# A change to a kernel

A Trainium2 kernel in raw Bass. Each change is traced through the code before it is run; then its result is given, and at the end why.

## The inputs

From the reference program:

~~~python
D_MODEL = 1024
BATCH = 1
SEQ = 256
DEPTH = 1
PLE_DIM = 256
HEAD_DIM = 64
NSA_HEADS = 8
NSA_KV_GROUPS = 2
NSA_GROUP_SIZE = NSA_HEADS // NSA_KV_GROUPS
NSA_CMP_LEN = 32
NSA_CMP_STRIDE = 16
NSA_SLC_BLOCK = 64
NSA_SLC_TOPK = 16
NSA_LOCAL_BLOCKS = 2
NSA_WINDOW = 512
DSA_HEADS = 8
IDX_HEADS = 8
IDX_DIM = 32
DSA_TOPK_MAX = 256
Q_BLOCK = 128
REL_BUCKETS = 32
REL_MAX_EXACT = 16
REL_MAX_DIST = 128
N_EXPERTS = 32
TOP_K = 4
D_FF = 1024
SWIGLU_LIMIT = 7.0
SWIGLU_ALPHA = 1.702
MOE_ROWS = 256
EPS = 1e-6
NEG_INF = -1e30
NSA_W = NSA_HEADS * HEAD_DIM
DSA_W = DSA_HEADS * HEAD_DIM
IN_SPLITS = (NSA_W, 6 * NSA_KV_GROUPS * HEAD_DIM, 3 * NSA_HEADS, DSA_W, DSA_W, DSA_W,
             IDX_HEADS * IDX_DIM, IDX_DIM, IDX_HEADS, D_MODEL, D_MODEL)
D_IN = sum(IN_SPLITS)
kernel_name = "hybrid_nsa_dsa_moe_block"
_drawn_inputs = setup_inputs
def setup_inputs(seed: int = 0) -> dict:
    key = jax.random.key(seed)
    ks = jax.random.split(key, 32)
    f32 = jnp.float32
    def nrm(k, shape, fan_in):
        return jax.random.normal(k, shape, f32) * (fan_in ** -0.5)
    def gain(k, shape):
        return 1.0 + 0.1 * jax.random.normal(k, shape, f32)
    L, dh = DEPTH, HEAD_DIM
    return {
        "x": jax.random.normal(ks[0], (BATCH, SEQ, D_MODEL), f32),
        "p": jax.random.normal(ks[1], (DEPTH, BATCH, SEQ, PLE_DIM), f32),
        "w_in": nrm(ks[2], (L, D_MODEL, D_IN), D_MODEL),
        "g_mix": gain(ks[3], (L, D_MODEL)),
        "g_q_nsa": gain(ks[4], (L, dh)),
        "g_k_nsa": gain(ks[5], (L, dh)),
        "g_q_dsa": gain(ks[6], (L, dh)),
        "g_k_dsa": gain(ks[7], (L, dh)),
        "pe_ck": 0.5 * jax.random.normal(ks[8], (L, NSA_CMP_LEN, dh), f32),
        "w_ck1": nrm(ks[9], (L, NSA_CMP_LEN, dh, dh), NSA_CMP_LEN * dh),
        "w_ck2": nrm(ks[10], (L, dh, dh), dh),
        "pe_cv": 0.5 * jax.random.normal(ks[11], (L, NSA_CMP_LEN, dh), f32),
        "w_cv1": nrm(ks[12], (L, NSA_CMP_LEN, dh, dh), NSA_CMP_LEN * dh),
        "w_cv2": nrm(ks[13], (L, dh, dh), dh),
        "w_branch_a": nrm(ks[14], (L, NSA_W, D_MODEL), NSA_W),
        "w_branch_b": nrm(ks[15], (L, DSA_W, D_MODEL), DSA_W),
        "w_out": nrm(ks[16], (L, D_MODEL, D_MODEL), D_MODEL),
        "rel_bias": 0.5 * jax.random.normal(ks[17], (REL_BUCKETS, NSA_HEADS + DSA_HEADS), f32),
        "g_ffn": gain(ks[18], (L, D_MODEL)),
        "w_router": nrm(ks[19], (L, D_MODEL, N_EXPERTS), D_MODEL),
        "b_router": 0.01 * jax.random.normal(ks[20], (L, N_EXPERTS), f32),
        "w_e1": nrm(ks[21], (L, N_EXPERTS, D_MODEL, 2 * D_FF), D_MODEL),
        "b_e1": 0.01 * jax.random.normal(ks[22], (L, N_EXPERTS, 2 * D_FF), f32),
        "w_e2": nrm(ks[23], (L, N_EXPERTS, D_FF, D_MODEL), D_FF),
        "b_e2": 0.01 * jax.random.normal(ks[24], (L, N_EXPERTS, D_MODEL), f32),
        "g_ple": gain(ks[25], (L, D_MODEL)),
        "w_ple": nrm(ks[26], (L, PLE_DIM, D_MODEL), PLE_DIM),
        "w_ple_gate": nrm(ks[27], (L, D_MODEL, D_MODEL), D_MODEL),
    }
def setup_inputs(seed=0):
    import zlib
    import numpy as np
    out = dict(_drawn_inputs(seed))
    spreads = {}
    factors = {'b_router': 2.967, 'b_e1': 8.0, 'b_e2': 8.0, 'g_ple': 3.34}
    for name, (base, spread) in spreads.items():
        noise = np.random.default_rng([zlib.crc32(name.encode()), seed]).standard_normal(out[name].shape)
        drawn = base * np.exp(spread * noise) if base else spread * noise
        out[name] = __import__('jax').numpy.asarray(drawn.astype(out[name].dtype))
    for name, factor in factors.items():
        out[name] = (out[name] * factor).astype(out[name].dtype)
    return out
~~~

## The kernel

This version passes the check below. Parts that the changes do not touch are left out, as marked.

~~~python
import math
from contextlib import ExitStack
import numpy as np
import concourse.bass as bass
from concourse import mybir
F32 = mybir.dt.float32
BF16 = mybir.dt.bfloat16
I32 = mybir.dt.int32
ALU = mybir.AluOpType
ACT = mybir.ActivationFunctionType
AX = mybir.AxisListType
P = 128
SEQ, DM = 256, 1024
TT = SEQ // P
KT = DM // P
# ... lines 16 to 22 left out
NE, TOPK, DFF = 32, 4, 1024
LIMIT, ALPHA = 7.0, 1.702
EPS = 1e-6
NEG = -1e30
BLOCKED, TAKEN = -3e38, -3.4e38
PLE = 256
# ... lines 29 to 34 stand in the diff
O_NQ, O_KV, O_NG, O_DQ, O_DK, O_DV, O_IQ, O_IK, O_IW, O_GA = 0, 512, 1280, 1304, 1816, 2328, 2840, 3096, 3128, 3136
ZW = O_GA
CHUNKS = [(O_IQ, O_GA - O_IQ), (O_DQ, 512), (O_DK, 512), (O_NQ, 512), (O_KV, 512), (O_KV + 512, O_DQ - O_KV - 512),
          (O_DV, 512), (O_GA, 512), (O_GA + 512, 512), (O_GA + 1024, 512), (O_GA + 1536, 512)]
NZ = len(CHUNKS)
C_IX, C_DQ, C_DK, C_NQ, C_N1, C_N2, C_DV, C_G = range(8)
ORDER = ["T:G", "T:X0", "T:X1", "T:X2", "T:X3", "Z0", "ER", "Z1", "T:IX0", "T:IX1", "Z2", "I", "T:DQ0", "T:DQ1", "Z3",
# ... lines 42 to 48 left out
TJOBS = [x for x in ORDER if x.startswith("T:")]
# ... lines 50 to 54 left out
NT = len(TJOBS)
# ... lines 56 to 66 left out
def block_kernel(nc, io, out):
    ctx = ExitStack()
    with ctx:
        def sb(name, words):
            return ctx.enter_context(nc.sbuf_tensor(name, [P, words], F32))
        def sem(name):
            return ctx.enter_context(nc.semaphore(name))
        ring = sb("ring", PIECES * 4096)
        wbuf = sb("wbuf", 4 * 4096)
# ... lines 76 to 78 left out
        oT = sb("oT", 2 * 4 * SEQ)
        misc = sb("misc", 2000)
        ps = [ctx.enter_context(nc.psum_tensor(f"ps{b}", [P, 512], F32)) for b in range(8)]
# ... lines 82 to 97 left out
        def bc(ap, n):
            return ap.unsqueeze(len(ap.shape)).to_broadcast(list(ap.shape) + [n])
        def bm(ap, n):
            s = list(ap.shape)
            return ap.unsqueeze(1).to_broadcast([s[0], n] + s[1:])
        m = Take(misc)
        const_all = misc[:, 0:544]
        ident, tri, ones, iota1 = m(128), m(128), m(128), m(2, 64)
        idmod = m(NE)
        gT = m(24)
        gqk = m(4, DH)
# ... lines 109 to 119 stand in the diff
        w = Take(ring)
        z = w(TT, ZW)
        bias = w(16, SEQ)
        xn = ring[:, 22528:24576].rearrange("p (t d) -> p t d", t=TT)
        sq = ring[:, 21504:22528].rearrange("p (t d) -> p t d", t=TT)
        ikZ, rl = xn[:, 0, :].rearrange("p (a b) -> p a b", a=4), xn[:, 1, :].rearrange("p (a b) -> p a b", a=2)
        qaT, qdT = w(4, SEQ), w(4, SEQ)
# ... lines 127 to 163 left out
        hTv = hT[:, :].rearrange("p (k t) -> p k t", k=KT)
# ... lines 165 to 169 left out
        wo = wbuf[:, 8192:16384].rearrange("p (k n) -> p k n", k=KT)
        merged, mtmp = xn, sq
        wple_g = wbuf[:, 0:8192].rearrange("p (k n) -> p k n", k=KT)
        wple = wbuf[:, 8192:10240].rearrange("p (k n) -> p k n", k=2)
        v = Take(wbuf, 10240)
        xeT = v(KT, SLOTS)
        gc, sg, lin, act, actT, oe = v(512), v(512), v(512), v(512), v(4, P), v(512)
# ... lines 177 to 188 stand in the diff
        xn3, sgate = xn, sq
        ring3 = ring[:, :].rearrange("p (i n) -> p i n", i=PIECES)
        ERW = 384
        er_dram = nc.dram_tensor("rel_rows", [16, ERW], F32).ap()
        er_rep = nc.dram_tensor("rel_rows_repeated", [16, P, ERW], F32).ap()
        ld_const, ld_x, ld_small, ld_tab, ld_ck = sem("ld_const"), sem("ld_x"), sem("ld_small"), sem("ld_tab"), sem("ld_ck")
        ld_w = [sem(f"ld_w{i}") for i in range(4)]
        ld_wab, ld_wo, ld_bias, st_er, st_rep, ld_route, ld_b1, ld_be2, ld_p, ld_ple, ld_ple_gate = (
            sem(n) for n in ("ld_wab", "ld_wo", "ld_bias", "st_er", "st_rep", "ld_route", "ld_b1", "ld_be2", "ld_p", "ld_ple", "ld_ple_gate"))
        piece = [sem(f"piece{i}") for i in range(PIECES)]
        gates_ready, zeroed, x_sq, x_rs, t_ps, t_ev, z_ps, z_ev = (
            sem(n) for n in ("gates_ready", "zeroed", "x_sq", "x_rs", "t_ps", "t_ev", "z_ps", "z_ev"))
        ikrep_ready, i_ps, i_rl, i_used, score_cut, selm_ready = (
            sem(n) for n in ("ikrep_ready", "i_ps", "i_rl", "i_used", "score_cut", "selm_ready"))
        n_var, n_rs, qn_ready = sem("n_var"), sem("n_rs"), sem("qn_ready")
        er_ps, er_sb = sem("er_ps"), sem("er_sb")
        zb_ready, h_ps, h_exp, hid_ready, kc_ps, kc_copied, v4_ready, kcn_ready = (
            sem(n) for n in ("zb_ready", "h_ps", "h_exp", "hid_ready", "kc_ps", "kc_copied", "v4_ready", "kcn_ready"))
        c_log, c_exp, c_ready = sem("c_log"), sem("c_exp"), sem("c_ready")
        s_ps, s_log, s_exp, s_prob, bd_ready, o_ps, o_ev = (
# ... lines 209 to 217 stand in the diff
                self.eng, self.s, self.n = eng, s, 0
            def __call__(self, ins):
                self.n += 1
                ins.then_inc(self.s, 1)
                self.eng.wait_ge(self.s, self.n)
        NORMS = [("dq", O_DQ, 8, 2, DH ** -0.5), ("dk", O_DK, 8, 3, 1.0), ("nq", O_NQ, 8, 0, DH ** -0.5),
                 ("ks", O_KV + 256, 2, 1, 1.0), ("kw", O_KV + 512, 2, 1, 1.0)]
        NORM_CHUNK = [C_DQ, C_DK, C_NQ, C_N1, C_N2]
        def expert_sems(tag):
# ... lines 227 to 237 stand in the diff
            else:
                eng.dma_start(ring3[:, i, :].rearrange("p (r n) -> p r n", r=RUN2), w2[e, i - UP]).then_inc(signal[i], 16)
        def rows_of(k):
            at = (k // RUN) * RUN * P + k % RUN
            return slice(at, at + RUN * P - RUN + 1, RUN)
        def expert_pe(te, a):
            s, col = a["s"], a["col"]
            mm, tr = nc.tensor.matmul, nc.tensor.transpose
            G, Lb, O, T = ps[0], ps[1], ps[2], ps[3]
# ... lines 247 to 253 left out
            def scatter():
                for t in range(TT):
                    for n in range(2):
                        h = slice(n * SLOTS, (n + 1) * SLOTS)
                        l = mm(ps[4 + 2 * t + n][:, :], wST[h, t * P:(t + 1) * P], oe[h, :], start=False, stop=False, skip_group_check=True)
# ... lines 259 to 265 stand in the diff
                    mm((G, Lb)[n // 2][(n % 2) * SLOTS:(n % 2 + 1) * SLOTS, :], sel, b1p[:, n * 512:(n + 1) * 512], start=True, stop=False)
                for i in range(UP):
                    te.wait_ge(a["piece"][i], it * 16 + 16)
                    for r in range(RUN):
                        k = RUN * i + r
                        for n in range(4):
                            l = mm((G, Lb)[n // 2][(n % 2) * SLOTS:(n % 2 + 1) * SLOTS, :], xeT[:, k, :],
                                   ring3[:, i, r * 2 * DFF + n * 512:r * 2 * DFF + (n + 1) * 512], start=False, stop=k == KT - 1)
                    l.then_inc(s["pieces_used"], 1)
                te.wait_ge(s["out_ready"], it + 1)
                te.wait_ge(s["wst_ready"], it + 1)
                scatter()
                te.wait_ge(s["ws_ready"], it + 1)
                for t in range(TT):
                    l = tr(T[:, t * P:(t + 1) * P], wS[:, t, :], ident)
                l.then_inc(s["wst_ps"], 1)
                te.wait_ge(s["s_ready"], it + 2)
                gather()
                te.wait_ge(s["wst_ready"], it + 2)
                te.wait_ge(s["act_ready"], it + 1)
# ... lines 286 to 288 left out
                te.wait_ge(s["at_ready"], it + 1)
                te.wait_ge(s["xe_ready"], it + 2)
                for i in range(UP, PIECES):
                    te.wait_ge(a["piece"][i], it * 16 + 16)
                    for r in range(RUN2):
                        h = i - UP
                        for n in range(2):
# ... lines 296 to 315 stand in the diff
            def one_hot(c):
                for t in range(TT):
                    l = d.tensor_scalar(S[:, t, :], i1, rank[:, t, c], None, ALU.is_equal)
# ... lines 319 to 330 stand in the diff
                else:
                    e = bass.ds(it % NE, 1)
                d.tensor_copy(sel, idmod[0:96, e].to_broadcast([96, SLOTS])).then_inc(s["sel_ready"], 1)
                one_hot(bass.ds(it + (col + 1), 1))
                for t in range(TT):
                    l = d.tensor_scalar(wS[:, t, :], iota1.rearrange("p a b -> p (a b)"), rank[:, t, bass.ds(it + col, 1)],
                                        Wt[:, t, bass.ds(it + col, 1)], ALU.is_equal, ALU.mult)
                l.then_inc(s["ws_ready"], 1)
                ve.wait_ge(s["pieces_used"], it * PIECES + UP)
                d.tensor_scalar(gc, ps[0][:, :], LIMIT, None, ALU.min).then_inc(s["gc_ready"], 1)
                d.tensor_scalar(lin, ps[1][:, :], LIMIT, -LIMIT, ALU.min, ALU.max).then_inc(s["lin_ready"], 1)
                ve.wait_ge(s["gc_ready"], it + 1)
                ve.wait_ge(s["lin_ready"], it + 1)
                d.scalar_tensor_tensor(lin, lin, 1.0, gc, ALU.add, ALU.mult).then_inc(s["glu_ready"], 1)
                ve.wait_ge(s["glu_ready"], it + 1)
                ve.wait_ge(s["sig_ready"], it + 1)
                d.tensor_tensor(act, lin, sg, ALU.mult).then_inc(s["act_ready"], 1)
                ve.wait_ge(s["xe_ps"], it + 2)
                take_rows()
        with nc.Block() as block:
            @block.sync
            def _(sp):
                sp.dma_start(x[:, :, :], io["x"][0].rearrange("(t p) d -> p t d", p=P)).then_inc(ld_x, 16)
                w_in = io["w_in"][0].rearrange("(k p) n -> p k n", p=P)
                for c, (o, n) in enumerate(CHUNKS):
# ... lines 356 to 364 left out
                    if c == 1:
                        sp.dma_start(tab[0:BUCKETS, :], io["rel_bias"]).then_inc(ld_tab, 16)
                        sp.dma_start(tab[BUCKETS:BUCKETS + 1, :], io["negrow"]).then_inc(ld_tab, 16)
                        sp.dma_start(onehot, io["onehot"]).then_inc(ld_tab, 16)
                        for i, n in enumerate(("g_q_nsa", "g_k_nsa", "g_q_dsa", "g_k_dsa")):
                            sp.dma_start(gqk[:, i, :], io[n].to_broadcast([P, DH])).then_inc(ld_small, 16)
                        for i, n in enumerate(("pe_ck", "pe_cv")):
                            sp.dma_start(pe_in[:, i, :], io[n][0].rearrange("(l q) d -> l (q d)", q=2)).then_inc(ld_small, 16)
                        for i, n in enumerate(("w_ck2", "w_cv2")):
                            sp.dma_start(ck2w[:, i, :], io[n][0]).then_inc(ld_small, 16)
                        sp.dma_start(wr.rearrange("p (q r) n -> p q r n", r=RUN), io["w_router"][0].rearrange("(q p r) n -> p q r n", p=P, r=RUN)).then_inc(ld_route, 16)
                        sp.dma_start(br, io["b_router"].to_broadcast([P, NE])).then_inc(ld_route, 16)
                    if c == 2:
                        for a, name in enumerate(("w_ck1", "w_cv1")):
                            sp.dma_start(wck1[:, a], io[name][0].rearrange("(l q) d e -> (q d) l e", q=2)).then_inc(ld_ck, 16)
                sp.wait_ge(z_ps, 2 * (NZ - 2))
                for g in range(2):
                    sp.dma_start(wa[g * DH:(g + 1) * DH], io["w_branch_a"][0].rearrange("(g j d) n -> g d j n", g=2, j=4)[g]).then_inc(ld_wab, 16)
                sp.dma_start(wb[:, :, :], io["w_branch_b"][0].rearrange("(j p) n -> p j n", p=P)).then_inc(ld_wab, 16)
                sp.wait_ge(z_ps, 2 * NZ)
                sp.dma_start(wo[:, :, :], io["w_out"][0].rearrange("(k p) n -> p k n", p=P)).then_inc(ld_wo, 16)
                sp.wait_ge(o_ev, NITEM)
                for i in range(4):
                    load(sp, 0, i, piece)
                sp.wait_ge(pr_used, 4)
                for q in range(3):
# ... lines 391 to 406 stand in the diff
                        load(sp, e, i, piece)
            @block.gpsimd
            def _(pool):
                ch = Chain(pool, pool_ch)
                g = nc.gpsimd
                ch(g.memset(half, -0.5))
# ... lines 413 to 421 left out
                def rsqrt(dst, src, scale, done):
                    ch(g.tensor_scalar(dst, src, scale, EPS, ALU.mult, ALU.add))
                    n = src.shape
                    e = half[0:n[0], 0:int(np.prod(n[1:]))]
                    if len(n) == 3:
                        e = e.rearrange("p (a b) -> p a b", a=n[1])
                    g.tensor_tensor(dst, dst, e, ALU.pow).then_inc(done, 1)
# ... lines 429 to 435 left out
                pool.dma_start(er_rep, er_dram.unsqueeze(1).to_broadcast([16, P, ERW])).then_inc(st_rep, 16)
                for n in range(2):
                    pool.wait_ge(n_var, n + 1)
                    rsqrt(v16, r16, 1.0 / DH, n_rs)
                    if n == 0:
                        pool.wait_ge(st_rep, 16)
                        pool.dma_start(bias, bass.AP(tensor=er_rep.tensor, offset=P - 1,
                                                     ap=[[ERW - 1, P], [P * ERW, 16], [1, SEQ]])).then_inc(ld_bias, 16)
# ... lines 444 to 454 left out
                pool.wait_ge(t_ps, TJOBS.index("T:R1") + 1)
                for u in range(8):
# ... lines 457 to 461 left out
                    g.tensor_tensor(Bd[u % 2][:, :, 0:n], bias[:, 8 + 2 * j:10 + 2 * j, o:o + n], bm(selm[:, t, 0:n], 2),
                                    ALU.add).then_inc(bd_ready, 1)
                    if u == 7:
                        pool.wait_ge(n_var, 6)
# ... lines 466 to 472 stand in the diff
                cst = io["consts"]
                sc.dma_start(const_all, cst).then_inc(ld_const, 16)
                for i, n in enumerate(("g_mix", "g_ple")):
                    sc.dma_start(grow[i * 8:(i + 1) * 8, :], io[n][0].rearrange("(k p) -> k p", p=P)).then_inc(ld_const, 16)
                sc.dma_start(gffn, io["g_ffn"][0].rearrange("(q c) -> q c", c=RUN * P)).then_inc(ld_const, 16)
                def tjob(name):
                    n = TJOBS.index(name)
                    b = ps[4 + n % 2]
                    sc.wait_ge(t_ps, n + 1)
# ... lines 482 to 484 left out
                    if kind == "G":
                        a.copy(gT, b[:, 0:24]).then_inc(t_ev, 1)
                        sc.wait_ge(t_ev, n + 1)
                    elif kind == "X":
# ... lines 489 to 491 left out
                        l.then_inc(t_ev, 1)
                    elif kind == "IX":
# ... lines 494 to 497 left out
                        l.then_inc(t_ev, 1)
                    elif kind in ("DQ", "NQ"):
                        q = qdT if kind == "DQ" else qaT
                        a.copy(q[:, :, tc], b[:, :].rearrange("p (j t) -> p j t", j=4)).then_inc(t_ev, 1)
                    elif kind == "DK":
                        v4 = b[:, :].rearrange("p (j t) -> p j t", j=4)
                        a.copy(kZd[0:DH, :, 0, tc], v4[0:DH])
                        a.copy(kZd[DH:P, :, 1, tc], v4[DH:P]).then_inc(t_ev, 1)
# ... lines 506 to 565 left out
                def evac_p(u):
# ... lines 567 to 571 left out
                    a.copy(PT[:, u % 2, 0:2 * nb, :], ps[4 + n % 2][:, 0:2 * nb * P].rearrange("p (a t) -> p a t", t=P)).then_inc(t_ev, 1)
                def evac_o(u):
# ... lines 574 to 578 left out
                    a.copy(oTv[:, 1 if i < 8 else 0, j, t * P:(t + 1) * P], ps[6 + i % 2][:, 0:P]).then_inc(o_ev, 1)
                def late_copies(u):
                    for c, t, k in LATE_OF[u]:
                        if k == KT - 1:
# ... lines 583 to 585 left out
                            a.activation(gates[:, t, o:o + 512], ps[t][:, :], ACT.Copy, scale=rs[:, t:t + 1]).then_inc(z_ev, 1)
                for u in range(STEPS):
# ... lines 588 to 591 left out
                    if u == C_SOFT:
                        for t in range(TT):
                            n = CMP_SEEN[t]
                            sc.wait_ge(c_log, t + 1)
                            a.activation(cL[:, t, :, 0:n], cL[:, t, :, 0:n], ACT.Exp).then_inc(c_exp, 1)
                    if u >= 1:
                        late_copies(u - 1)
                    if 3 <= u < NU + 3:
                        evac_p(u - 3)
                        if u - 3 == C_AFTER:
                            tjob("T:C0")
                            tjob("T:C1")
                    if u >= 4:
                        evac_o(u - 4)
                late_copies(STEPS - 1)
# ... lines 607 to 651 stand in the diff
                d = nc.vector
                ch = Chain(ve, dve_ch)
                ve.wait_ge(ld_x, 16)
                for t in range(TT):
# ... lines 656 to 661 stand in the diff
                    src = z[:, :, o:o + h * DH]
                    ch(d.tensor_tensor(sq[:, :, 0:h * DH], src, src, ALU.mult))
                    d.tensor_reduce(r16[:, :, 0:h], sq[:, :, 0:h * DH].rearrange("p t (h e) -> p t h e", h=h), AX.X, ALU.add).then_inc(n_var, 1)
                def norm_mul(n, at):
# ... lines 666 to 698 left out
                for i in range(6):
                    ve.wait_ge(i_rl, i + 1)
                    if i < 4:
                        parts = [(1, 4 * (i // 2) + 2 * (i % 2) + r, rl[:, i % 2, r * SEQ:(r + 1) * SEQ], SEQ) for r in range(2)]
                    else:
                        parts = [(0, 4 * (i - 4) + r, rl[:, i % 2, r * P:(r + 1) * P], P) for r in range(4)]
# ... lines 705 to 775 left out
                for u in range(NU + 2):
# ... lines 777 to 822 left out
                    if u == KEYS_AT:
# ... lines 824 to 828 left out
                        d.tensor_reduce(ckr[0:NCMP, 2:4], kcq[0:NCMP], AX.X, ALU.add).then_inc(n_var, 1)
                    if u == NORMED_AT:
                        ve.wait_ge(n_rs, 6)
                        ch(d.tensor_tensor(kcq[0:NCMP], kc, bc(ckr[0:NCMP, 0:2], DH), ALU.mult))
                        d.tensor_tensor(kcs[0:NCMP], kcq[0:NCMP], bm(gqk[0:NCMP, 1, :], 2), ALU.mult).then_inc(kcn_ready, 1)
# ... lines 834 to 837 left out
                for i in range(4):
# ... lines 839 to 843 left out
                    d.tensor_tensor(merged[:, t, n:n + 512], mtmp[:, 0, :], mtmp[:, 1, :], ALU.add).then_inc(pr_used, 1)
# ... lines 845 to 847 left out
                for i, lo in enumerate((NE, 2 * NE, 2 * NE)):
                    hi = lo + NE
                    ch(d.tensor_tensor(b1f[lo:hi], b1f[lo:hi], b1p[lo:hi], ALU.subtract))
                    l = d.tensor_copy(b1p[lo:hi], b1f[lo:hi])
# ... lines 852 to 905 stand in the diff
                mm, tr = nc.tensor.matmul, nc.tensor.transpose
                te.wait_ge(ld_const, 16 * 4)
                def tbank(n):
                    if n >= 2:
                        te.wait_ge(t_ev, n - 1)
                    return ps[4 + n % 2]
# ... lines 912 to 1080 left out
                def half_rows(src, n, at, cols):
                    b = tbank(NT + at)
                    t, k0 = n // 2, 4 * (n % 2)
                    for i in range(4):
                        l = tr(b[:, i * P:(i + 1) * P], src[:, t, cols(k0 + i)], ident)
                    l.then_inc(t_ps, 1)
# ... lines 1087 to 1089 left out
                def w_out(i):
                    t, n = i // 2, (i % 2) * 512
                    te.wait_ge(t_ev, NT + 2 * t + 2)
                    te.wait_ge(pr_used, 3 + t)
                    for k in range(KT):
                        l = mm(ps[i][:, :], hTv[:, k, t * P:(t + 1) * P], wo[:, k, n:n + 512], start=k == 0, stop=k == KT - 1)
                    l.then_inc(wo_ps, 1)
# ... lines 1097 to 1107 stand in the diff
                merged_rows(0)
                merged_rows(1)
                branch(3)
                merged_rows(2)
                te.wait_ge(ld_wo, 16)
                w_out(0)
                merged_rows(3)
# ... lines 1115 to 1163 stand in the diff
                return eng.If(eng.value_load(cmaxi[0:1, 0:1], min_val=0, max_val=SEQ) > SLOTS)
            @block.sync
            def _(sp):
                with some(sp):
                    for i in range(PIECES):
                        load(sp, 0, i, rest["piece"])
                    with sp.Fori(1, rest["visits"]) as it:
                        for i in range(PIECES):
                            sp.wait_ge(rest["s"]["pieces_used"], it * PIECES - PIECES + (i + 1))
# ... lines 1173 to 1185 left out
        x3_ready, p_sq, p_rs, p_ps, p_ev, g_ps, g_sig, g_used, o_ready, st_out = (
            sem(n) for n in ("x3_ready", "p_sq", "p_rs", "p_ps", "p_ev", "g_ps", "g_sig", "g_used", "o_ready", "st_out"))
        with nc.Block() as block:
            @block.gpsimd
            def _(pool):
                g = nc.gpsimd
                pool.wait_ge(p_sq, 1)
                g.tensor_scalar(rs, ssx, 1.0 / DM, EPS, ALU.mult, ALU.add).then_inc(p_rs, 1)
                pool.wait_ge(p_rs, 1)
                g.tensor_tensor(rs, rs, half[:, 0:2], ALU.pow).then_inc(p_rs, 1)
# ... lines 1196 to 1228 left out
            def _(te):
                mm, tr = nc.tensor.matmul, nc.tensor.transpose
# ... lines 1231 to 1274 left out
def kernel(**inputs):
# ... lines 1276 to 1280 left out
    io = {n: nc.dram_tensor(f"in_{n}", a.shape, mybir.dt.from_np(a.dtype), kind="ExternalInput").ap() for n, a in arrays.items()}
# ... lines 1282 to 1285 left out
~~~

## The check

Each version is built for the chip and then run in the instruction-level simulator with its race detector on. The run must end, and the outputs must be finite and agree with the reference within bounds. A version can fail by a data race, a semaphore race, a deadlock, NaN or inf, wrong values, a read of memory that it has not written, or a refusal by the build. The simulator fills memory that was never written with NaN and refuses most reads of bytes that still belong to an earlier tile. The race detector takes semaphore waits and drains, with what follows from them, as order. Queue order serves between TensorE's matmuls and transposes, except in the row-tile case below; on another engine it does not order a compute instruction's write after an earlier compute instruction's read, whatever the distance. It also counts as data races, when nothing orders them, two engines on one PSUM bank and 32-partition quadrant, reads included; two matmuls from different row tiles of one tiling mode into one bank and quadrant; and two Pool instructions in which different Q7 cores both read or both write the same 16 partitions, the cores being counted from each operand's start partition. A wait on an engine's compute instruction covers its earlier compute instructions. Most reads of SBUF or PSUM bytes last written under another tensor's name are refused, padding included.

## Change 1, to the kernel above

~~~diff
--- before.py
+++ after.py
@@ -29,6 +29,7 @@
 SLOTS = 64
 ROUNDS = SEQ // SLOTS
 PIECES = 6
+PLE_AFTER = 12
 UP = 4
 RUN = 2
 RUN2 = 4
@@ -109,11 +110,11 @@
         wr, br = m(KT, NE), m(NE)
         rs, ssx = m(2), m(2)
         half = m(64)
-        Mt = m(TT, NE)
-        top8, e4, lg, eq = m(TT, 8), m(TT, TOPK), m(TT, NE), m(TT, TOPK, NE)
-        idx8 = m(TT, 8, dt=mybir.dt.uint32)
-        idxf = m(TT, 8)
-        sm2, cnt, cmax = m(TT, 2), m(NE), m(1)
+        Mt, lgx, ex = m(TT, NE), m(TT, NE), m(TT, NE)
+        Mb = m(TT, NE, dt=BF16)
+        tri_ones = m(2, P, dt=BF16)
+        top8, lg = m(TT, 8), m(TT, NE)
+        sm2, cmax = m(TT, 2), m(1)
         cmaxi = m(1, dt=I32)
         sel = m(SLOTS, parts=96, dt=BF16)
         S = m(TT, SLOTS, dt=BF16)
@@ -177,12 +178,11 @@
         wS, wST = v(TT, P), v(TT * P)
         rank = v(TT, ROUNDS * NE + 1)
         Wt = v(TT, ROUNDS * NE)
-        be2, WT = oT[0:NE, 1024:2048], v(SEQ, parts=NE)
         hp = gat[:, 0:3072].bitcast(BF16).rearrange("p (q t d) -> p q t d", q=3, t=TT)
         b1p = gat[0:96, 3072:4096].bitcast(BF16)
         b1f = oT[0:96, :]
-        xh = [wbuf[:, 0:DM], wbuf[:, 11264:12288]]
-        xr = [wbuf[:, DM:2 * DM], wbuf[:, 13312:14336]]
+        xr = [wbuf[:, 0:DM], wbuf[:, DM:2 * DM]]
+        xT = [hTv[:, :, 0:P], wbuf[:, 2 * DM:3 * DM].rearrange("p (k t) -> p k t", k=KT)]
         pin, pT = oT[:, 0:512].rearrange("p (t d) -> p t d", t=TT), oT[:, 512:1024].rearrange("p (k t) -> p k t", k=2)
         pl = hT[:, :].rearrange("p (t d) -> p t d", t=TT)
         x3T = ring[:, 0:KT * SEQ].rearrange("p (k t) -> p k t", k=KT)
@@ -209,9 +209,9 @@
             sem(n) for n in ("s_ps", "s_log", "s_exp", "s_prob", "bd_ready", "o_ps", "o_ev"))
         pr_ps, pr_used, mg_ready, wo_ps, x2_ready, f_sq, f_rs = (
             sem(n) for n in ("pr_ps", "pr_used", "mg_ready", "wo_ps", "x2_ready", "f_sq", "f_rs"))
-        rt_ps, lg_ready, rt_exp, m_ready, rk_ps, rank_ready, wt_ready, y_init, hp_ready, b1_ready, ranks_taken, xr_ready, dup_ready = (
-            sem(n) for n in ("rt_ps", "lg_ready", "rt_exp", "m_ready", "rk_ps", "rank_ready", "wt_ready", "y_init",
-                             "hp_ready", "b1_ready", "ranks_taken", "xr_ready", "dup_ready"))
+        rt_ps, lg_ready, rt_exp, m_ready, rk_ps, wr_ready, wt_ready, y_init, hp_ready, b1_ready, ranks_taken, xr_ready, dup_ready, h0_ready, oe_zero = (
+            sem(n) for n in ("rt_ps", "lg_ready", "rt_exp", "m_ready", "rk_ps", "wr_ready", "wt_ready", "y_init",
+                             "hp_ready", "b1_ready", "ranks_taken", "xr_ready", "dup_ready", "h0_ready", "oe_zero"))
         dve_ch, pool_ch, act_ch = sem("dve_chain"), sem("pool_chain"), sem("act_chain")
         class Chain:
             def __init__(self, eng, s):
@@ -227,11 +227,11 @@
             names = ("pieces_used", "s_ready", "sel_ready", "xe_ps", "xe_ready", "gc_ready", "lin_ready", "glu_ready", "sig_ready",
                      "act_ready", "at_ps", "at_ready", "wst_ps", "ws_ready", "wst_ready", "out_ready")
             return {n: sem(f"{n}_{tag}") for n in names}
-        y_done, pl_ps, pl_ev = sem("y_done"), sem("pl_ps"), sem("pl_ev")
+        y_done, pl_ps, pl_ev, pt_ps, pt_ev = (sem(n) for n in ("y_done", "pl_ps", "pl_ev", "pt_ps", "pt_ev"))
         w1 = io["w_e1"][0].rearrange("e (q p r) n -> e q p r n", p=P, r=RUN)
         w2 = io["w_e2"][0].rearrange("e (h p r) n -> e h p r n", p=P, r=RUN2)
-        first = dict(s=expert_sems("a"), piece=piece, col=0, visits=NE)
-        rest = dict(s=expert_sems("b"), piece=[sem(f"piece_b{i}") for i in range(PIECES)], col=NE, visits=(ROUNDS - 1) * NE)
+        first = dict(s=expert_sems("a"), piece=piece, col=0, visits=NE, pre=1)
+        rest = dict(s=expert_sems("b"), piece=[sem(f"piece_b{i}") for i in range(PIECES)], col=NE, visits=(ROUNDS - 1) * NE, pre=0)
         def load(eng, e, i, signal):
             if i < UP:
                 eng.dma_start(ring3[:, i, :].rearrange("p (r n) -> p r n", r=RUN), w1[e, i]).then_inc(signal[i], 16)
@@ -259,7 +259,12 @@
                 return l
             te.wait_ge(s["s_ready"], 1)
             gather()
-            with te.Fori(0, a["visits"]) as it:
+            if a is first:
+                te.wait_ge(wt_ready, 1)
+                for t in range(TT):
+                    l = tr(T[:, t * P:(t + 1) * P], Wt[:, t, :], ident)
+                l.then_inc(s["wst_ps"], 1)
+            def visit(it):
                 te.wait_ge(s["sel_ready"], it + 1)
                 te.wait_ge(s["xe_ready"], it + 1)
                 for n in range(4):
@@ -296,20 +301,65 @@
                             l = mm(O[n * SLOTS:(n + 1) * SLOTS, :], actT[:, r, h * SLOTS:(h + 1) * SLOTS],
                                    ring3[:, i, r * DM + n * 512:r * DM + (n + 1) * 512], start=h == 0 and r == 0, stop=h == 1 and r == RUN2 - 1)
                     l.then_inc(s["pieces_used"], 1)
+            if a is first:
+                te.wait_ge(y_init, 1)
+                with te.Fori(0, PLE_AFTER) as it:
+                    visit(it)
+                ple_pe(te)
+                with te.Fori(PLE_AFTER, NE) as it:
+                    visit(it)
+            else:
+                with te.Fori(0, a["visits"]) as it:
+                    visit(it)
             te.wait_ge(s["out_ready"], a["visits"] + 1)
             te.wait_ge(s["wst_ready"], a["visits"] + 1)
             scatter().then_inc(y_done, 1)
+        def ple_pe(te):
+            mm, tr = nc.tensor.matmul, nc.tensor.transpose
+            te.wait_ge(ld_p, 16)
+            for k in range(2):
+                for t in range(TT):
+                    l = tr(ps[3][:, k * SEQ + t * P:k * SEQ + (t + 1) * P], pin[:, t, k * P:(k + 1) * P], ident)
+            l.then_inc(pt_ps, 1)
+            te.wait_ge(pt_ev, 1)
+            te.wait_ge(ld_ple, 16)
+            for i in range(4):
+                t, n = i // 2, (i % 2) * 512
+                if i == 3:
+                    te.wait_ge(pl_ev, 1)
+                for k in range(2):
+                    l = mm(ps[(0, 1, 3, 0)[i]][:, :], pT[:, k, t * P:(t + 1) * P], wple[:, k, n:n + 512], start=k == 0, stop=k == 1)
+                l.then_inc(pl_ps, 1)
+            te.wait_ge(pl_ev, 4)
+        def ple_act(sc):
+            sc.wait_ge(pt_ps, 1)
+            nc.scalar.copy(pT, ps[3][:, :].rearrange("p (k t) -> p k t", k=2)).then_inc(pt_ev, 1)
+            for i in range(4):
+                sc.wait_ge(pl_ps, i + 1)
+                nc.scalar.copy(pl[:, i // 2, (i % 2) * 512:(i % 2 + 1) * 512], ps[(0, 1, 3, 0)[i]][:, :]).then_inc(pl_ev, 1)
         def expert_act(sc, a):
             s = a["s"]
-            with sc.Fori(0, a["visits"]) as it:
+            if a is first:
+                sc.wait_ge(s["wst_ps"], 1)
+                nc.scalar.copy(wST, ps[3][:, 0:TT * P]).then_inc(s["wst_ready"], 1)
+            def visit(it):
                 sc.wait_ge(s["gc_ready"], it + 1)
                 nc.scalar.activation(sg, gc, ACT.Sigmoid, scale=ALPHA).then_inc(s["sig_ready"], 1)
-                sc.wait_ge(s["wst_ps"], it + 1)
+                sc.wait_ge(s["wst_ps"], it + (1 + a["pre"]))
                 nc.scalar.copy(wST, ps[3][:, 0:TT * P]).then_inc(s["wst_ready"], 1)
                 sc.wait_ge(s["at_ps"], it + 1)
                 nc.scalar.copy(actT.rearrange("p j t -> p (j t)"), ps[3][:, :]).then_inc(s["at_ready"], 1)
                 sc.wait_ge(s["pieces_used"], it * PIECES + PIECES)
                 nc.scalar.copy(oe, ps[2][:, :]).then_inc(s["out_ready"], 1)
+            if a is first:
+                with sc.Fori(0, PLE_AFTER) as it:
+                    visit(it)
+                ple_act(sc)
+                with sc.Fori(PLE_AFTER, NE) as it:
+                    visit(it)
+            else:
+                with sc.Fori(0, a["visits"]) as it:
+                    visit(it)
         def expert_dve(ve, a):
             s, col, d = a["s"], a["col"], nc.vector
             i1 = iota1[:, 0, :]
@@ -319,12 +369,17 @@
                 l.then_inc(s["s_ready"], 1)
             def take_rows():
                 d.tensor_tensor(xeT, ps[2][:, :].rearrange("p (k c) -> p k c", k=KT), bc(gT[:, 16:24], SLOTS), ALU.mult).then_inc(s["xe_ready"], 1)
-            ve.wait_ge(hp_ready, 4)
-            d.memset(oe, 0.0).then_inc(s["out_ready"], 1)
-            d.memset(wST, 0.0).then_inc(s["wst_ready"], 1)
-            one_hot(slice(col, col + 1))
+            if a is rest:
+                d.memset(oe, 0.0).then_inc(s["out_ready"], 1)
+                d.memset(wST, 0.0).then_inc(s["wst_ready"], 1)
+                one_hot(slice(col, col + 1))
             ve.wait_ge(s["xe_ps"], 1)
             take_rows()
+            if a is first:
+                ve.wait_ge(t_ev, NT + 8)
+                for b in range(4, 8):
+                    l = d.memset(ps[b][:, :], 0.0)
+                l.then_inc(y_init, 1)
             with ve.Fori(0, a["visits"]) as it:
                 if a is first:
                     e = bass.ds(it, 1)
@@ -391,16 +446,18 @@
                     sp.dma_start(b1f[q * NE:(q + 1) * NE, :], io["b_e1"][0]).then_inc(ld_b1, 16)
                 load(sp, 0, 4, piece)
                 w_gate = io["w_ple_gate"][0].rearrange("(k p) n -> p k n", p=P)
-                sp.dma_start(wple_g[:, 2:KT], w_gate[:, 2:KT]).then_inc(ld_ple_gate, 16)
+                sp.dma_start(wple_g[:, 3:KT], w_gate[:, 3:KT]).then_inc(ld_ple_gate, 16)
                 sp.wait_ge(t_ev, NT + 4)
                 load(sp, 0, 5, piece)
                 sp.wait_ge(b1_ready, 1)
-                sp.dma_start(be2, io["b_e2"][0]).then_inc(ld_be2, 16)
                 sp.dma_start(pin, io["p"][0, 0].rearrange("(t p) d -> p t d", p=P)).then_inc(ld_p, 16)
                 sp.wait_ge(wo_ps, 4)
+                for n in range(2):
+                    sp.dma_start(oe[n * SLOTS:n * SLOTS + NE, :], io["b_e2"][0][:, n * 512:(n + 1) * 512]).then_inc(ld_be2, 16)
                 sp.dma_start(wple, io["w_ple"][0].rearrange("(k p) n -> p k n", p=P)).then_inc(ld_ple, 16)
-                sp.wait_ge(hp_ready, 2)
-                sp.dma_start(wple_g[:, 0:2], w_gate[:, 0:2]).then_inc(ld_ple_gate, 16)
+                sp.wait_ge(rt_ps, 2)
+                sp.wait_ge(hp_ready, 4)
+                sp.dma_start(wple_g[:, 0:3], w_gate[:, 0:3]).then_inc(ld_ple_gate, 16)
                 with sp.Fori(1, NE) as e:
                     for i in range(PIECES):
                         sp.wait_ge(first["s"]["pieces_used"], e * PIECES - PIECES + (i + 1))
@@ -466,7 +523,12 @@
                         rsqrt(ckr[0:NCMP, 0:2], ckr[0:NCMP, 2:4], 1.0 / DH, n_rs)
                 for t in range(TT):
                     pool.wait_ge(f_sq, t + 1)
-                    rsqrt(rs[:, t:t + 1], ssx[:, t:t + 1], 1.0 / DM, f_rs)
+                    g.tensor_tensor(rs[:, t:t + 1], ssx[:, t:t + 1], half[:, 0:1], ALU.pow).then_inc(f_rs, 1)
+                pool.wait_ge(wo_ps, 4)
+                g.memset(oe[NE:SLOTS, :], 0.0).then_inc(oe_zero, 1)
+                pool.wait_ge(ld_be2, 32)
+                pool.wait_ge(oe_zero, 1)
+                g.memset(oe[SLOTS + NE:2 * SLOTS, :], 0.0).then_inc(first["s"]["out_ready"], 1)
             @block.scalar
             def _(sc):
                 a = nc.scalar
@@ -607,45 +669,40 @@
                 sc.wait_ge(z_ev, 2 * NZ)
                 for t in range(TT):
                     a.activation(gates[:, t, :], gates[:, t, :], ACT.Sigmoid).then_inc(gates_ready, 1)
-                def part(q, t, n):
-                    sc.wait_ge(xr_ready, n)
-                    a.copy(hp[:, q, t], xr[t]).then_inc(hp_ready, 1)
-                for n in range(4):
+                def merged_copy(n):
                     k = NT + n
                     sc.wait_ge(t_ps, k + 1)
                     t, k0 = n // 2, 4 * (n % 2)
                     a.copy(hTv[:, k0:k0 + 4, t * P:(t + 1) * P], ps[4 + k % 2][:, :].rearrange("p (k t) -> p k t", k=4)).then_inc(t_ev, 1)
-                part(1, 0, 1)
-                part(2, 0, 2)
-                for n in range(4):
+                def x_copy(n):
                     k = NT + 4 + n
                     sc.wait_ge(t_ps, k + 1)
                     if n == 0:
                         sc.wait_ge(wo_ps, 2)
-                    if n == 2:
-                        sc.wait_ge(wo_ps, 4)
                     t, k0 = n // 2, 4 * (n % 2)
-                    for i in range(4):
-                        l = a.activation(hTv[:, k0 + i, t * P:(t + 1) * P], ps[4 + k % 2][:, i * P:(i + 1) * P], ACT.Copy,
-                                         scale=gT[:, 16 + k0 + i:17 + k0 + i])
-                    l.then_inc(t_ev, 1)
-                sc.wait_ge(t_ps, NT + 9)
-                a.copy(pT, ps[4 + NT % 2][:, :].rearrange("p (k t) -> p k t", k=2)).then_inc(t_ev, 1)
-                part(1, 1, 3)
+                    a.copy(xT[t][:, k0:k0 + 4, :], ps[4 + k % 2][:, :].rearrange("p (k t) -> p k t", k=4)).then_inc(t_ev, 1)
+                def hi(t):
+                    sc.wait_ge(f_rs, t + 1)
+                    for n in range(2):
+                        c = slice(n * 512, (n + 1) * 512)
+                        a.activation(hp[:, 0, t, c], x[:, t, c], ACT.Copy, scale=rs[:, t:t + 1]).then_inc(h0_ready, 1)
+                def mid(t):
+                    for n in range(2):
+                        sc.wait_ge(xr_ready, 2 * t + n + 1)
+                        c = slice(n * 512, (n + 1) * 512)
+                        a.copy(hp[:, 1, t, c], xr[t][:, c]).then_inc(h0_ready, 1)
+                for n in range(4):
+                    merged_copy(n)
+                x_copy(0)
+                x_copy(1)
+                hi(0)
+                mid(0)
+                x_copy(2)
+                x_copy(3)
+                hi(1)
+                mid(1)
                 sc.wait_ge(lg_ready, 1)
-                a.activation(e4, e4, ACT.Exp).then_inc(rt_exp, 1)
-                def ple_copy(i):
-                    sc.wait_ge(pl_ps, i + 1)
-                    a.copy(pl[:, i // 2, (i % 2) * 512:(i % 2 + 1) * 512], ps[i][:, :]).then_inc(pl_ev, 1)
-                sc.wait_ge(rt_ps, 2)
-                ple_copy(0)
-                ple_copy(1)
-                part(2, 1, 4)
-                ple_copy(2)
-                ple_copy(3)
-                k = NT + 9
-                sc.wait_ge(t_ps, k + 1)
-                a.copy(WT, ps[4 + k % 2][0:NE, 0:SEQ]).then_inc(t_ev, 1)
+                a.activation(ex, lgx, ACT.Exp).then_inc(rt_exp, 1)
                 expert_act(sc, first)
             @block.vector
             def _(ve):
@@ -656,6 +713,8 @@
                     l = d.tensor_tensor_reduce(out=xn[:, t, :], in0=x[:, t, :], in1=x[:, t, :], scale=1.0, scalar=0.0,
                                                op0=ALU.mult, op1=ALU.add, accum_out=ssx[:, t:t + 1])
                 l.then_inc(x_sq, 1)
+                ve.wait_ge(ld_const, 16 * 4)
+                d.tensor_copy(tri_ones.rearrange("p a t -> p (a t)"), const_all[:, P:3 * P])
                 def norm_sq(n):
                     _, o, h, _, _ = NORMS[n]
                     ve.wait_ge(z_ev, 2 * (NORM_CHUNK[n] + 1))
@@ -852,54 +911,79 @@
                     if i < 2:
                         ch(l)
                 l.then_inc(b1_ready, 1)
-                def ffn_input(t):
-                    for n in range(2):
-                        ve.wait_ge(wo_ps, 2 * t + n + 1)
-                        xs = x[:, t, n * 512:(n + 1) * 512]
-                        d.tensor_tensor(xs, ps[2 * t + n][:, :], xs, ALU.add).then_inc(x2_ready, 1)
-                    ve.wait_ge(x2_ready, 2 * t + 2)
-                    d.tensor_tensor_reduce(out=xh[t], in0=x[:, t, :], in1=x[:, t, :], scale=1.0, scalar=0.0,
-                                           op0=ALU.mult, op1=ALU.add, accum_out=ssx[:, t:t + 1]).then_inc(f_sq, 1)
-                    ve.wait_ge(f_rs, t + 1)
-                    ch(d.tensor_scalar(xh[t], x[:, t, :], rs[:, t:t + 1], None, ALU.mult))
-                    ch(d.tensor_copy(hp[:, 0, t], xh[t]))
-                    d.tensor_tensor(xr[t], xh[t], hp[:, 0, t], ALU.subtract).then_inc(xr_ready, 1)
-                def second_remainder(t):
-                    ve.wait_ge(xr_ready, 2 * t + 1)
-                    ve.wait_ge(hp_ready, 2 * t + 1)
-                    d.tensor_tensor(xr[t], xr[t], hp[:, 1, t], ALU.subtract).then_inc(xr_ready, 1)
-                ffn_input(0)
-                second_remainder(0)
-                ffn_input(1)
                 ve.wait_ge(ld_route, 32)
-                for t in range(TT):
+                d.tensor_tensor(wr, wr, bc(gT[:, 16:24], NE), ALU.mult).then_inc(wr_ready, 1)
+                def add(i):
+                    t, c = i // 2, slice((i % 2) * 512, (i % 2 + 1) * 512)
+                    ve.wait_ge(wo_ps, i + 1)
+                    d.tensor_tensor(x[:, t, c], ps[i][:, :], x[:, t, c], ALU.add).then_inc(x2_ready, 1)
+                def square(i):
+                    t, c = i // 2, slice((i % 2) * 512, (i % 2 + 1) * 512)
+                    ve.wait_ge(x2_ready, i + 1)
+                    l = d.tensor_tensor_reduce(out=xr[t][:, c], in0=x[:, t, c], in1=x[:, t, c], scale=1.0 / DM,
+                                               scalar=EPS if i % 2 == 0 else sm2[:, t, 0:1],
+                                               op0=ALU.mult, op1=ALU.add, accum_out=sm2[:, t, 0:1] if i % 2 == 0 else ssx[:, t:t + 1])
+                    if i % 2 == 0:
+                        ch(l)
+                    else:
+                        l.then_inc(f_sq, 1)
+                def remainder(t, n):
+                    c = slice(n * 512, (n + 1) * 512)
+                    ve.wait_ge(h0_ready, 4 * t + n + 1)
+                    d.scalar_tensor_tensor(xr[t][:, c], x[:, t, c], rs[:, t:t + 1], hp[:, 0, t, c], ALU.mult, ALU.subtract).then_inc(xr_ready, 1)
+                def last_part(t, n):
+                    c = slice(n * 512, (n + 1) * 512)
+                    ve.wait_ge(h0_ready, 4 * t + 2 + n + 1)
+                    d.tensor_tensor(hp[:, 2, t, c], xr[t][:, c], hp[:, 1, t, c], ALU.subtract).then_inc(hp_ready, 1)
+                def choose(t):
                     ve.wait_ge(rt_ps, t + 1)
                     ch(d.scalar_tensor_tensor(lg[:, t, :], ps[6 + t][:, 0:NE], rs[:, t:t + 1], br, ALU.mult, ALU.add))
                     ch(d.max(top8[:, t, :], lg[:, t, :]))
-                d.tensor_tensor(e4, top8[:, :, 0:TOPK], bc(top8[:, :, 0], TOPK), ALU.subtract).then_inc(lg_ready, 1)
-                for t in range(TT):
-                    l = d.max_index(idx8[:, t, :], top8[:, t, :], lg[:, t, :])
-                ch(l)
-                ch(d.tensor_copy(idxf, idx8))
-                ch(d.tensor_scalar(idxf, idxf, 1.0, None, ALU.add))
-                ch(d.tensor_tensor(eq, iota1[:, 0, 0:NE].unsqueeze(1).unsqueeze(1).to_broadcast([P, TT, TOPK, NE]), bc(idxf[:, :, 0:TOPK], NE), ALU.is_equal))
-                d.tensor_reduce(Mt, eq.rearrange("p t k e -> p t e k"), AX.X, ALU.add).then_inc(m_ready, 1)
+                    ch(d.tensor_scalar(lgx[:, t, :], lg[:, t, :], top8[:, t, 0:1], None, ALU.subtract))
+                    ch(d.memset(top8[:, t, TOPK:8], -TAKEN))
+                    ch(d.match_replace(lg[:, t, :], top8[:, t, :], lg[:, t, :], TAKEN))
+                    d.tensor_scalar(Mb[:, t, :], lg[:, t, :], (BLOCKED + TAKEN) / 2, None, ALU.is_lt).then_inc(m_ready, 1)
+                add(0)
+                add(1)
+                square(0)
+                square(1)
+                add(2)
+                square(2)
+                for n in range(2):
+                    remainder(0, n)
+                for n in range(2):
+                    last_part(0, n)
+                choose(0)
+                add(3)
+                square(3)
+                remainder(1, 0)
+                remainder(1, 1)
+                choose(1)
+                last_part(1, 0)
+                last_part(1, 1)
+                ve.wait_ge(m_ready, 2)
+                d.tensor_copy(Mt, Mb).then_inc(lg_ready, 1)
+                ve.wait_ge(lg_ready, 1)
+                ve.wait_ge(rk_ps, 1)
+                ch(d.scalar_tensor_tensor(rank[:, :, 0:NE], ps[7][:, P:P + TT * NE].rearrange("p (t e) -> p t e", t=TT), 1.0, Mt, ALU.add, ALU.mult))
+                i1 = iota1[:, 0, :]
+                for t in range(TT):
+                    l = d.tensor_scalar(S[:, t, :], i1, rank[:, t, 0:1], None, ALU.is_equal)
+                l.then_inc(first["s"]["s_ready"], 1)
                 ve.wait_ge(rt_exp, 1)
-                ch(d.tensor_reduce(sm2[:, :, 0], e4, AX.X, ALU.add))
+                ch(d.tensor_tensor(ex, ex, Mt, ALU.mult))
+                ch(d.tensor_reduce(sm2[:, :, 0], ex, AX.X, ALU.add))
                 ch(d.reciprocal(sm2[:, :, 1], sm2[:, :, 0]))
-                ch(d.tensor_tensor(e4, e4, bc(sm2[:, :, 1], TOPK), ALU.mult))
-                ch(d.tensor_tensor(eq, eq, bc(e4, NE), ALU.mult))
-                d.tensor_reduce(Wt[:, :, 0:NE], eq.rearrange("p t k e -> p t e k"), AX.X, ALU.add).then_inc(wt_ready, 1)
-                ve.wait_ge(wt_ready, 1)
-                second_remainder(1)
-                ve.wait_ge(rk_ps, 1)
-                for t in range(TT):
-                    ch(d.scalar_tensor_tensor(rank[:, t, 0:NE], ps[7][:, t * NE:(t + 1) * NE], 1.0, Mt[:, t, :], ALU.add, ALU.mult))
+                for t in range(TT):
+                    l = d.tensor_scalar(Wt[:, t, :].rearrange("p (r e) -> p r e", r=ROUNDS), bm(ex[:, t, :], ROUNDS), sm2[:, t, 1:2], None, ALU.mult)
+                l.then_inc(wt_ready, 1)
+                for t in range(TT):
                     for r in range(1, ROUNDS):
                         d.tensor_scalar(rank[:, t, r * NE:(r + 1) * NE], rank[:, t, 0:NE], float(-SLOTS * r), None, ALU.add)
-                        d.tensor_copy(Wt[:, t, r * NE:(r + 1) * NE], Wt[:, t, 0:NE])
-                ch(d.tensor_reduce(cmax, ps[7][:, 2 * NE:3 * NE], AX.X, ALU.max))
+                ve.wait_ge(rk_ps, 2)
+                ch(d.tensor_reduce(cmax, ps[7][:, P + 2 * NE:P + 3 * NE], AX.X, ALU.max))
                 d.tensor_copy(cmaxi, cmax).then_inc(ranks_taken, 1)
+                ve.wait_ge(ranks_taken, 1)
                 expert_dve(ve, first)
             @block.tensor
             def _(te):
@@ -1097,11 +1181,12 @@
                 def x_rows(n):
                     te.wait_ge(x2_ready, n + 1)
                     half_rows(x, n, 4 + n, rows_of)
-                def router(t):
-                    te.wait_ge(t_ev, NT + 6 + 2 * t)
-                    for k in range(KT):
-                        l = mm(ps[6 + t][:, 0:NE], hTv[:, k, t * P:(t + 1) * P], wr[:, k, :], start=k == 0, stop=k == KT - 1)
-                    l.then_inc(rt_ps, 1)
+                def router(t, ks):
+                    te.wait_ge(t_ev, NT + 4 + 2 * t + (ks[-1] // 4 + 1))
+                    for k in ks:
+                        l = mm(ps[6 + t][:, 0:NE], xT[t][:, k, :], wr[:, k, :], start=k == 0, stop=k == KT - 1)
+                    if ks[-1] == KT - 1:
+                        l.then_inc(rt_ps, 1)
                 branch(0)
                 branch(1)
                 branch(2)
@@ -1115,49 +1200,22 @@
                 w_out(1)
                 w_out(2)
                 x_rows(0)
+                x_rows(1)
+                te.wait_ge(wr_ready, 1)
+                router(0, range(KT))
+                x_rows(2)
                 w_out(3)
-                x_rows(1)
-                x_rows(2)
-                te.wait_ge(ld_route, 32)
-                router(0)
+                router(1, range(4))
                 x_rows(3)
-                router(1)
-                def ple(i):
-                    t, n = i // 2, (i % 2) * 512
-                    for k in range(2):
-                        l = mm(ps[i][:, :], pT[:, k, t * P:(t + 1) * P], wple[:, k, n:n + 512], start=k == 0, stop=k == 1)
-                    l.then_inc(pl_ps, 1)
-                b = tbank(NT + 8)
-                te.wait_ge(ld_p, 16)
-                for k in range(2):
-                    for t in range(TT):
-                        l = tr(b[:, k * SEQ + t * P:k * SEQ + (t + 1) * P], pin[:, t, k * P:(k + 1) * P], ident)
-                l.then_inc(t_ps, 1)
-                te.wait_ge(t_ev, NT + 9)
-                te.wait_ge(ld_ple, 16)
-                for i in range(2):
-                    ple(i)
-                te.wait_ge(m_ready, 1)
-                mm(ps[7][:, 0:NE], tri, Mt[:, 0, :], start=True, stop=True)
-                mm(ps[7][:, NE:2 * NE], ones, Mt[:, 0, :], start=True, stop=False)
-                mm(ps[7][:, NE:2 * NE], tri, Mt[:, 1, :], start=False, stop=True)
-                mm(ps[7][:, 2 * NE:3 * NE], ones, Mt[:, 0, :], start=True, stop=False)
-                mm(ps[7][:, 2 * NE:3 * NE], ones, Mt[:, 1, :], start=False, stop=True).then_inc(rk_ps, 1)
-                for i in range(2, 4):
-                    ple(i)
-                b = tbank(NT + 9)
-                te.wait_ge(wt_ready, 1)
-                for t in range(TT):
-                    l = tr(b[0:NE, t * P:(t + 1) * P], Wt[:, t, 0:NE], ident)
-                l.then_inc(t_ps, 1)
-                te.wait_ge(t_ev, NT + 10)
-                te.wait_ge(ld_be2, 16)
-                te.wait_ge(ranks_taken, 1)
-                te.wait_ge(pl_ev, 4)
+                router(1, range(4, KT))
+                te.wait_ge(m_ready, 2)
+                rk = ps[7][:, P:P + 3 * NE]
+                mm(rk[:, 0:2 * NE], tri_ones[:, 0, :], Mb.rearrange("p t e -> p (t e)"), start=True, stop=False, skip_group_check=True)
+                mm(rk[:, NE:2 * NE], tri_ones[:, 1, :], Mb[:, 0, :], start=False, stop=True, skip_group_check=True).then_inc(rk_ps, 1)
+                for t in range(TT):
+                    l = mm(rk[:, 2 * NE:3 * NE], tri_ones[:, 1, :], Mb[:, t, :], start=t == 0, stop=t == TT - 1)
+                l.then_inc(rk_ps, 1)
                 te.wait_ge(hp_ready, 4)
-                for t in range(TT):
-                    for n in range(2):
-                        mm(ps[4 + 2 * t + n][:, :], WT[:, t * P:(t + 1) * P], be2[:, n * 512:(n + 1) * 512], start=True, stop=False, skip_group_check=True)
                 expert_pe(te, first)
         with nc.Block() as block:
             def some(eng):
~~~

### Trace

1. Hunks, in order.
- `PLE_AFTER = 12`.
- `misc`: new `lgx`, `ex`, `Mb` (bf16), `tri_ones` (bf16); `e4`, `eq`, `idx8` go.
- `wbuf`: `xr` = words 0:1024 and 1024:2048; `xT[0]` in `hTv`, `xT[1]` = words 2048:3072; `be2`, `WT` go.
- New semaphores `wr_ready`, `h0_ready`, `oe_zero`, `pt_ps`, `pt_ev`; `pre` offsets.
- `expert_pe`: a `Wt` transpose into ps[3] before the loop; the loop splits at 12 around `ple_pe` (banks 3, then 0, 1, 3, 0).
- `ple_act`, and a first `wST` copy in `expert_act`.
- `expert_dve`: memsets only for `rest`; `first` zeroes ps[4..7], then `y_init`.
- Sync: `wple_g` split at k=3; `b_e2` loaded into `oe`.
- Pool: bare `pow`; two `oe` memsets, the second raising `out_ready`.
- ScalarE: `x_copy`, `hi`, `mid`, Exp.
- VectorE: `tri_ones` copy; `add`, `square`, `remainder`, `last_part`, `choose`; ranks and weights.
- TensorE: router on `xT`, rank matmuls at ps[7][:, 128:224].

2. Counts. `h0_ready` runs 1,2 (hi 0), 3,4 (mid 0), 5,6, 7,8. `remainder` waits 4t+n+1 = 1,2,5,6; `last_part` waits 3,4,7,8. `mid` waits `xr_ready` 1,2,3,4, one per remainder. `hp_ready` reaches 4 from four `last_part`. `router(0)` waits `t_ev` NT+6, `router(1, range(4))` NT+7, the last NT+8, matching `x_copy` 1, 2, 3. All match their producers.

3. Is there a cycle? TensorE `x_rows(2)` needs `x2_ready` 3 (`add(2)`, after `w_out(2)`, already issued). VectorE `remainder(0)` needs `hi(0)`, which follows `x_copy(1)` and needs `f_rs` 1 from `square(1)`. `choose(0)` needs `router(0)`; `add(3)` needs `w_out(3)`, behind `x_rows(2)`, whose `tbank(NT+6)` needs `t_ev` NT+5. `x_rows(3)` needs `add(3)`. `hi(1)` follows `x_copy(3)` and needs `square(3)`. Every wait has a producer issued earlier: no cycle.

4. `xT[0]` overwrites `hTv[:, :, 0:P]`, read by `w_out(0)` and `w_out(1)`: `sc.wait_ge(wo_ps, 2)` closes it. `xT[1]` lies in `wbuf`, so the removed `wo_ps, 4` wait is not needed for `hTv`. `wple_g[:, 3:KT]` begins at word 3072, clear of `xT[1]`. `wple_g[:, 0:3]` waits `rt_ps` 2 (last reader of `xT[1]`) and `hp_ready` 4 (last readers of `xr`; `mid` is covered through `h0_ready` 8). `square(0)` writes `xr[0]` after `wo_ps` 1, behind all branch matmuls on TensorE.

5. `oe` is words 13312:13824 (10240 + 512 + five times 512), inside `wo` (8192:16384). The DMA and Pool both wait `wo_ps` 4. The DMAs write partitions 0:32 and 64:96, Pool 32:64 and 96:128. The two Pool memsets are separated by `pool.wait_ge(oe_zero, 1)`, and `ld_be2` 32 precedes `out_ready` 1, which the first `scatter` waits for. Later writes of `oe` follow `pieces_used` 6, behind that scatter.

6. `rank`, `Wt`, `wST` also lie in `wo`. VectorE writes them after `add(3)` waited `wo_ps` 4; `wST` follows `wt_ready`. `Wt[:, t, :]` holds four copies of 32 columns, so `wST` rows 0:32 and 64:96 carry the weights, and rows 32:64, 96:128 meet zero rows of `oe`. The first scatter then adds weights times `b_e2`, as the removed matmuls did. The extra column `rank[:, t, 128]` has no printed writer through `rank`; it holds what the `wo` load left there.

7. Who orders the zeroing of ps[4..7]?
- Banks 4, 5: ScalarE `x_copy` reads, covered by `ve.wait_ge(t_ev, NT + 8)`.
- Bank 6: `choose(0)` read, covered by its `ch`.
- Bank 7: TensorE writes covered by `rk_ps` 2; VectorE reads covered by the `ch` on the `cmax` reduce.
- TensorE waits `y_init` 1 before the first scatter. The Trainium skill, page "PSUM — Partial Sum Buffer", states that a zero seed is right with the written-bit set or clear on trn2. Cleared columns are overwritten and then accumulate.

8. Rank matmuls in bank 7. They wait `m_ready` 2, after `choose(1)` read columns 0:32. First: `start=True` over 128:192, tri times both tiles. Second: ones times `Mb[:, 0]` accumulates on 160:192 and raises `rk_ps` 1. The next two matmuls, `mm(rk[:, 2 * NE:3 * NE], ..., start=t == 0, ...)`, write columns 192:224 of bank 7, all 128 partitions, with no wait between them and `rk_ps` 1.

9. Who reads bank 7 at `rk_ps` 1? VectorE: `ve.wait_ge(rk_ps, 1)` then `scalar_tensor_tensor(rank[:, :, 0:NE], ps[7][:, P:P + TT * NE]...)`, columns 128:192, all partitions. Is this read after the third and fourth matmuls? VectorE waits `rk_ps` 2 only later, before the `cmax` reduce. Its other waits before the read: `m_ready` 2 and `lg_ready` 1 are its own; `rt_ps` 2 is `router(1)`, earlier than these matmuls; `h0_ready` 8 comes from ScalarE, whose latest TensorE wait is `t_ps` NT+8 (`x_rows(3)`). None covers them. Is the read before them? They are gated only by `m_ready` 2, raised before the read. Neither order exists. The columns differ, but the check counts two engines on one bank and quadrant as a race, and the same PSUM page states that disjoint columns of one bank still collide. The old code raised `rk_ps` on the fifth and last matmul; the split removes that cover. This is an unordered pair on every schedule.

10. Remaining places.
- `tri_ones`: written early by VectorE after `ld_const` 64, read by TensorE after `m_ready`, a later VectorE instruction; covered.
- `wr` scaling: `ld_route` 32, then `wr_ready`; the wait of VectorE on the `gT` copy lies in lines left out.
- `ex`: ScalarE waits `lg_ready` 1, which follows `lgx` writes; VectorE waits `rt_exp`.
- `wst_ready`: visit 0 waits 1 (first copy) before scatter and the ps[3] transposes, then 2; ScalarE waits `wst_ps` it+2. Final wait is 33 = 1 + 32.
- `ple_pe` after visit 11: ps[3] was last read by the `actT` copy, covered by `at_ready` 12; banks 0, 1 by `act_ready` 12. The `i == 2` write of ps[3] follows `pt_ev`; `i == 3` waits `pl_ev` 1; visit 12 follows `pl_ev` 4. `pl` overwrites `hT` long after `router(0)`.
- `choose`: `-TAKEN` = 3.4e38 is below the fp32 maximum 3.4028e38; entries 4:8 match nothing, top four become `TAKEN` and pass `is_lt` -3.2e38.
- Rank-round writes without `ch` read `rank[:, t, 0:NE]`, already chained, and `ranks_taken` covers them before the loop.
- Legality: bf16 with bf16 in the rank matmuls; Pool touches only SBUF; the PSUM memsets are fp32. Whether `tensor_tensor_reduce` accepts an AP as `scalar`, the Trainium skill does not say.

11. Weighing. Counts, cycles and values close on the printed lines. The one fault shown is step 9: the VectorE read of bank 7 after `rk_ps` 1 against the two count matmuls into the same bank. It is present on every schedule and comes before the expert loop. A build refusal over the AP scalar or `match_replace` remains possible but unsupported. The forecast is a data race on PSUM bank 7.

Verdict before the run: it fails with a data race (chance of passing: 7 in 100).

### Result

The version failed with a data race.

~~~text
RaceCondition: Serialization hazard (Pool instruction with Q7 core 2 writing SBUF partitions 32-47 then Pool instruction with Q7 core 0 writing SBUF partitions 32-47): the earlier instruction is Pool instruction #46 and engine Pool is only synchronized with Pool instructions through #45 when the current instruction issues; two Q7 cores both reading, or both writing, the same 16 SBUF partitions at the same time can corrupt data and hang the Pool engine (seen on trn2 hardware). Make the Pool engine wait for the earlier instruction's completion before it issues the current one.
Earlier instruction:
I-257 :  PL TensorTensor wait:S[f_sq]>=2 out=[dt.float32@misc_set+1113:[[2000, 128], [1, 1]]] in=[dt.float32@misc_set+1115:[[2000, 128], [1, 1]], dt.float32@misc_set+1116:[[2000, 128], [1, 1]]] op=AluOpType.pow  update:S[f_rs]++1
Current instruction:
I-259 :  PL Memset wait:S[wo_ps]>=4 out=[dt.float32@wbuf_set+537600:[[16384, 32], [1, 512]]] mode=Const constant=0  update:S[oe_zero]++1
~~~

## Trying a fix

The message names two Pool instructions. I-257 is the `pow` for t=1, waiting `f_sq` 2 and raising `f_rs`; it writes `rs` from partition 0, so Q7 core 2 writes partitions 32-47. I-259 is the added `g.memset(oe[NE:SLOTS, :], 0.0)`; it starts at partition 32, so core 0 writes 32-47. Between them stands only `pool.wait_ge(wo_ps, 4)`, a TensorE count that does not cover the `pow`. Step 5 compared only the two memsets. Pool must wait for `f_rs` 2 before the first memset; that also covers the second, at partition 96. Moving the memsets alone to other partitions would break the zero rows. The companion slip is step 9: `ve.wait_ge(rk_ps, 1)` leaves two bank 7 matmuls uncovered, so it must wait 2.

~~~diff
--- before.py
+++ after.py
@@ -526,4 +526,5 @@
                     g.tensor_tensor(rs[:, t:t + 1], ssx[:, t:t + 1], half[:, 0:1], ALU.pow).then_inc(f_rs, 1)
                 pool.wait_ge(wo_ps, 4)
+                pool.wait_ge(f_rs, 2)
                 g.memset(oe[NE:SLOTS, :], 0.0).then_inc(oe_zero, 1)
                 pool.wait_ge(ld_be2, 32)
@@ -965,5 +966,5 @@
                 d.tensor_copy(Mt, Mb).then_inc(lg_ready, 1)
                 ve.wait_ge(lg_ready, 1)
-                ve.wait_ge(rk_ps, 1)
+                ve.wait_ge(rk_ps, 2)
                 ch(d.scalar_tensor_tensor(rank[:, :, 0:NE], ps[7][:, P:P + TT * NE].rearrange("p (t e) -> p t e", t=TT), 1.0, Mt, ALU.add, ALU.mult))
                 i1 = iota1[:, 0, :]
~~~

`f_rs` reaches 2 when the second `pow` completes, so both memsets follow it. The `pow` needs only `f_sq`, which does not depend on `oe`, so no cycle arises. The last count matmuls have no wait after the first pair, so `rk_ps` 2 always arrives, and VectorE now waits for it before its read of bank 7. What remains is a fault in left-out lines or a wrong value in the new router arithmetic; the other printed counts close, so a pass is likely. Chance of passing: 80 in 100.

The patched version passed the check.

The pass confirms that the `f_rs` wait cures the Pool pair, though the patched version was not run on a chip. The bank 7 hunk orders that pair, but no run reported it or tested the hunk alone. It gives up the overlap of the rank read with the last two count matmuls, and the later `ve.wait_ge(rk_ps, 2)` is now redundant. "so it must wait 2" is false: another bank would also serve.

## Why change 1 failed

The check counts the Q7 cores of a Pool instruction from the start partition of each operand, so two writes to unrelated bytes can still bring two cores to the same 16 partitions. This rule comes from the check and the message. In the kernel before the change the `oe` memset ran on VectorE, and no Pool instruction followed the last `ALU.pow` in that block.

The message says the hazard was seen on trn2. This kernel was not run on a chip.

The trace in hindsight. The forecast of a data race was right, but by a wrong cause: step 9 decided it with the bank 7 conflict, which holds on the printed lines but which no run reported. Step 5 tested the two memsets against each other and skipped the pow before them. Step 11 is false where it says "The one fault shown is step 9": the printed lines hold two. The Pool pair is met first, since its pow follows `square(3)`, ahead of `choose(1)` and `m_ready` 2. The pass of the patched version, which keeps the AP `scalar` and `match_replace`, settles the doubts of steps 10 and 11 about them. Step 10 (`gT` wait) rested on left-out lines.

To carry over. When a change adds or moves a Pool instruction, or removes a wait between two of them, count the Q7 cores of each operand from its start partition. Compare it with every other Pool instruction that no wait orders against it. Different cores that both read or both write the same 16 partitions are a fault, even on unrelated bytes.
